# A change to a kernel

A Trainium2 kernel in raw Bass. Each change is traced through the code before it is run; then its result is given, and at the end why.

## The inputs

From the reference program:

~~~python
D_MODEL = 1024
BATCH = 1
SEQ = 256
DEPTH = 2
CHUNK = 64
N_A_LAYERS = DEPTH // 2
N_B_LAYERS = DEPTH - N_A_LAYERS
N_DENSE_LAYERS = (DEPTH + 1) // 2
N_MOE_LAYERS = DEPTH // 2
A_HEADS = 8
A_HEAD_DIM = D_MODEL // A_HEADS
A_WIDTH = A_HEADS * A_HEAD_DIM
A_CONV = 4
A_IN_COLS = 4 * A_WIDTH + 2 * A_HEADS
B_Q_HEADS = 16
B_KV_HEADS = 4
B_HEAD_DIM = 64
B_GROUP = B_Q_HEADS // B_KV_HEADS
WINDOW = 128
WINDOW_CHUNKS = WINDOW // CHUNK
BAND = (WINDOW_CHUNKS + 1) * CHUNK
REL_BUCKETS = 32
REL_MAX_DIST = 128
D_FF = 2816
N_EXPERTS = 8
TOP_K = 2
D_FF_EXPERT = 3584
MOE_BLOCK = 256
EPS = 1e-6
kernel_name = "hybrid_yoco_deltanet_swa_sink_moe"
_drawn_inputs = setup_inputs
def setup_inputs(seed: int = 0) -> dict:
    key = jax.random.key(seed)
    ks = iter(jax.random.split(key, 32))
    f32 = jnp.float32
    def nrm(shape, scale):
        return jax.random.normal(next(ks), shape, f32) * scale
    def gain(shape):
        return 1.0 + nrm(shape, 0.02)
    dt = jnp.exp(jax.random.uniform(next(ks), (N_A_LAYERS, A_HEADS), f32,
                                    math.log(1e-3), math.log(1e-1)))
    return {
        "x": nrm((BATCH, SEQ, D_MODEL), 1.0),
        "attn_norm_w": gain((DEPTH, D_MODEL)),
        "ffn_norm_w": gain((DEPTH, D_MODEL)),
        "a_w_in": nrm((N_A_LAYERS, D_MODEL, A_IN_COLS), D_MODEL ** -0.5),
        "a_conv_w": nrm((N_A_LAYERS, A_CONV, 3 * A_WIDTH), A_CONV ** -0.5),
        "a_a_log": jnp.log(jax.random.uniform(next(ks), (N_A_LAYERS, A_HEADS), f32, 1.0, 16.0)),
        "a_dt_bias": dt + jnp.log(-jnp.expm1(-dt)),
        "a_onorm_w": gain((N_A_LAYERS, A_HEAD_DIM)),
        "a_w_out": nrm((N_A_LAYERS, A_WIDTH, D_MODEL), A_WIDTH ** -0.5),
        "kv_norm_w": gain((D_MODEL,)),
        "w_kv": nrm((D_MODEL, 2 * B_KV_HEADS * B_HEAD_DIM), D_MODEL ** -0.5),
        "b_w_q": nrm((N_B_LAYERS, D_MODEL, B_Q_HEADS * B_HEAD_DIM), D_MODEL ** -0.5),
        "b_sinks": nrm((N_B_LAYERS, B_Q_HEADS), 0.5),
        "b_w_o": nrm((N_B_LAYERS, B_Q_HEADS * B_HEAD_DIM, D_MODEL), (B_Q_HEADS * B_HEAD_DIM) ** -0.5),
        "rel_bias": nrm((REL_BUCKETS, B_Q_HEADS), 0.5),
        "ffn_w_gate": nrm((N_DENSE_LAYERS, D_MODEL, D_FF), D_MODEL ** -0.5),
        "ffn_w_up": nrm((N_DENSE_LAYERS, D_MODEL, D_FF), D_MODEL ** -0.5),
        "ffn_w_down": nrm((N_DENSE_LAYERS, D_FF, D_MODEL), D_FF ** -0.5),
        "moe_router": nrm((N_MOE_LAYERS, D_MODEL, N_EXPERTS), D_MODEL ** -0.5),
        "moe_w_gate": nrm((N_MOE_LAYERS, N_EXPERTS, D_MODEL, D_FF_EXPERT), D_MODEL ** -0.5),
        "moe_w_up": nrm((N_MOE_LAYERS, N_EXPERTS, D_MODEL, D_FF_EXPERT), D_MODEL ** -0.5),
        "moe_w_down": nrm((N_MOE_LAYERS, N_EXPERTS, D_FF_EXPERT, D_MODEL), D_FF_EXPERT ** -0.5),
        "final_norm_w": gain((D_MODEL,)),
    }
def setup_inputs(seed=0):
    import zlib
    import numpy as np
    out = dict(_drawn_inputs(seed))
    spreads = {}
    factors = {'kv_norm_w': 4.477, 'b_sinks': 40.213, 'final_norm_w': 7.971}
    for name, (base, spread) in spreads.items():
        noise = np.random.default_rng([zlib.crc32(name.encode()), seed]).standard_normal(out[name].shape)
        drawn = base * np.exp(spread * noise) if base else spread * noise
        out[name] = __import__('jax').numpy.asarray(drawn.astype(out[name].dtype))
    for name, factor in factors.items():
        out[name] = (out[name] * factor).astype(out[name].dtype)
    return out
~~~

## The kernel

This version passes the check below. Parts that the changes do not touch are left out, as marked.

~~~python
import math
from contextlib import ExitStack
import numpy as np
import concourse.bass as bass
from concourse import mybir
F32 = mybir.dt.float32
F32R = mybir.dt.float32r
I32 = mybir.dt.int32
U32 = mybir.dt.uint32
ALU = mybir.AluOpType
ACT = mybir.ActivationFunctionType
AX = mybir.AxisListType
P = 128
T, D = 256, 1024
NT, KT = T // P, D // P
C = 64
NC = T // C
# ... lines 18 to 25 left out
FF, FS = 2816, 256
E, TOPK = 8, 2
FE, ES = 3584, 512
NF, NE = FF // FS, FE // ES
BLOCK = 128
OVER = TOPK * T // (BLOCK + 1)
ITEMS = E + OVER
EPS = 1e-6
LEVELS = 6
def bucket_table():
    rel = np.arange(RELS) - (2 * C + C - 1)
    nb = BUCKETS // 2
    exact = nb // 2
    dist = np.abs(rel)
    far = np.maximum(dist, 1).astype(np.float32)
    large = exact + (np.log(far / np.float32(exact)) / np.float32(math.log(MAX_DIST / exact))
                     * np.float32(nb - exact)).astype(np.int32)
    large = np.minimum(large, nb - 1)
    return np.where(rel > 0, nb, 0) + np.where(dist < exact, dist, large)
def constants():
    parts, at, off = [], {}, 0
    def add(name, a):
        nonlocal off
        full = np.zeros((P, a.shape[1]), np.float32)
        full[:a.shape[0]] = a
        at[name] = (off, a.shape[1])
        off += a.shape[1]
        parts.append(full)
    r = np.arange(P)
    same = (r[:, None] // C) == (r[None, :] // C)
# ... lines 56 to 61 stand in the diff
    add("upto", same & (r[:, None] <= r[None, :]))
    add("chunk_ones", same)
    for par in range(2):
        add(f"chunk{par}", np.broadcast_to(r[:, None] // C == par, (P, P)))
# ... lines 66 to 68 left out
    add("iota", np.broadcast_to(r[None, :], (P, P)))
# ... lines 70 to 75 left out
    hot = np.zeros((BUCKETS, RELS + 1))
    hot[bucket_table(), np.arange(RELS)] = 1.0
    add("bucket_hot", hot)
    return np.ascontiguousarray(np.concatenate(parts, axis=1).astype(np.float32)), at
class Chain:
    def __init__(self, eng, sem):
        self.eng, self.sem, self.base, self.n = eng, sem, 0, 0
# ... lines 83 to 92 left out
def trunk(nc, ins, consts, cat, out):
    ctx = ExitStack()
    with ctx:
        def sb(name, shape, dt=F32):
            return ctx.enter_context(nc.sbuf_tensor(name, shape, dt))
        def sem(name):
            return ctx.enter_context(nc.semaphore(name))
        slot0 = -(-nc.sbuf_base // 64) * 64
        slot_space = sb("slot_space", [P, 3 * KT * 512 + 16])
        slot = [nc.alloc_sbuf_tensor_at(f"weights{k}", [P, KT * 512], F32, offset=slot0 + 4 * k * KT * 512)
                for k in range(3)]
        h = sb("h", [P, NT, D])
        xt0 = -(-nc.sbuf_base // 64) * 64
        xt_space = sb("xt_space", [P, KT * T + 16])
        xt = nc.alloc_sbuf_tensor_at("xt", [P, KT, T], F32, offset=xt0)
        xn0 = -(-nc.sbuf_base // 64) * 64
        xn_space = sb("xn_space", [P, NT * D + 16])
        xn = nc.alloc_sbuf_tensor_at("xn", [P, NT, D], F32, offset=xn0)
        rows = [sb(f"norm_row{k}", [P, D]) for k in range(2)]
        cst = sb("cst", [P, consts.shape[1]])
        sm = sb("sm", [P, 832])
        router = sb("router", [P, KT, E])
# ... lines 115 to 120 stand in the diff
            return nc.alloc_sbuf_tensor_at(name, [P, words], F32R, offset=at)
        whi = [rounded(f"weights_hi{k}", 4096, ws0 + 4 * o_) for k, o_ in enumerate((20480, 16384, 8192))]
        wlo = [rounded(f"weights_lo{k}", 4096, ws0 + 4 * o_) for k, o_ in enumerate((24576, 12288, 4096))]
# ... lines 124 to 126 left out
        x0h = rounded("qkv_x_hi", KT * T, ws0 + 4 * 24064)
        x0l = rounded("qkv_x_lo", KT * T, xn0)
        hTh = rounded("hidden_hi", 512, ws0 + 4 * 1024)
        hTl = rounded("hidden_lo", 512, ws0 + 4 * 1536)
        xth = rounded("x_hi", KT * T, xt0)
        xtl = rounded("x_lo", KT * T, ws0 + 4 * 2048)
# ... lines 133 to 138 stand in the diff
            return cst[:, o:o + n]
        def view(t, off, *dims):
            n = 1
            for d in dims:
                n *= d
            v = t[:, off:off + n]
            if len(dims) == 2:
                return v.rearrange("p (a b) -> p a b", b=dims[1])
            if len(dims) == 3:
                return v.rearrange("p (a b c) -> p a b c", b=dims[1], c=dims[2])
            return v
# ... lines 150 to 154 left out
        d4 = [view(s, 0, 4, D) for s in slot]
        kq = view(ws, 0, 2, H, T)
        vT = view(ws, 4096, H, T)
        conv = view(ws, 6144, 2, T)
        sq = view(ws, 6656, 2, H, T)
# ... lines 160 to 178 left out
        S = view(ws, 27136, H, DH)
# ... lines 180 to 185 left out
        qT2 = view(ws, 2048, PAIRS, T)
        kT2 = view(ws, 4096, KVH, T)
        kN = view(ws, 14336, 2, T)
        vS = view(ws, 5120, NT, T)
        biasR = view(ws, 6144, PAIRS, BAND)
        bias = view(ws, 7680, PAIRS, BAND)
        sc = [view(ws, 9216 + 2048 * k, PAIRS, T) for k in range(2)]
        pT = [view(ws, 13312 + 512 * k, 4, P) for k in range(2)]
        Pm = view(ws, 2048, NT, P)
# ... lines 195 to 200 stand in the diff
        alog = view(sm, 120, 8)
        dtb = view(sm, 128, 8)
        beta = view(sm, 136, NT, 8)
# ... lines 204 to 208 left out
        kbs = view(sm, 280, NU)
        ssq = view(sm, 712, 2, NU)
        rkq = view(sm, 744, 2, NU)
# ... lines 212 to 217 stand in the diff
        sink = view(sm, 344, PAIRS)
        mxa = view(sm, 352, PAIRS)
        den = view(sm, 368, PAIRS)
# ... lines 221 to 229 left out
        wgt = view(sm, 492, NT, 8)
        pos = view(sm, 508, NT, 8)
# ... lines 232 to 236 left out
        ei = view(sm, 566, ITEMS + 1)
        posi = view(sm, 600, NT, ITEMS + 1)
        wi = view(sm, 640, NT, ITEMS + 2)
        posc = view(sm, 690, NT)
# ... lines 241 to 248 left out
        s_ss, s_rstd, s_xn, s_tp = sem("s_ss"), sem("s_rstd"), sem("s_xn"), sem("s_tp")
# ... lines 250 to 252 left out
        s_h = sem("s_h")
# ... lines 254 to 280 left out
            sem(n) for n in ("s_sc", "s_scb", "s_sub", "s_exp", "s_esk", "s_p", "s_pt", "s_pTc", "s_pv", "s_oT2"))
        s_aw = sem("s_aw")
        s_router, s_log, s_gd, s_ge, s_selr, s_posmm, s_items = (
# ... lines 284 to 289 stand in the diff
        s_out = sem("s_out")
        s_first, s_first_f = sem("s_first"), sem("s_first_f")
        PRE = [3, 3, 3]
# ... lines 293 to 302 left out
        moe = Mlp(m_g, m_u, m_t, m_d, m_act, m_hid, m_hT, m_hTl, NF, KT * ES)
# ... lines 304 to 309 left out
        def _(sp):
            sp.dma_start(h[:, :, :], ins["x"][0].rearrange("(t p) d -> p t d", p=P)).then_inc(s_x, 16)
            def load(k, dst, src, free=None, count=0):
                if free is not None:
                    sp.wait_ge(free, count)
                sp.dma_start(dst, src).then_inc(loaded[k], 16)
            sp.wait_ge(s_const, 16)
# ... lines 317 to 326 left out
            df = view(slot[2], 0, 2, D)
            def ffn_gu(k, w, s, free, count):
                load(k, gf[k], w[:, bass.ds(s * FS, FS)].rearrange("(k p) n -> p k n", p=P), free, count)
            def ffn_d(s, free, count):
                load(2, df, wd[bass.ds(s * FS, FS), :].rearrange("(k p) n -> p k n", p=P), free, count)
            ffn_gu(1, wu, 0, s_gate_mm, 4)
            sp.dma_start(first_gate, cols(wg, 0, FS)).then_inc(s_first_f, 16)
# ... lines 334 to 336 left out
            with sp.Fori(2, NF) as s:
# ... lines 338 to 345 left out
            sp.wait_ge(f_g, NF)
            sp.dma_start(view(first_chunk, 0, KT, ES), cols(mg[0], 0, ES)).then_inc(s_first, 16)
            load(0, g8[0], cols(ins["b_w_o"][0], 0, 512), s_vmm2, 1)
            load(1, g8[1], cols(ins["b_w_o"][0], 512, 512), s_qmm, 2)
# ... lines 350 to 355 stand in the diff
            def e_load(i, e, e1, last):
                def gu(k, w, x, f, s):
                    load(k, g8[k], w[bass.ds(x, 1), :, bass.ds(f * ES, ES)].rearrange("e (k p) n -> p (e k) n", p=P),
                         w_lo[k], s * 2 + 2 * NF)
                def dn(f, s):
                    load(2, d4[2],
                         md[bass.ds(e, 1), bass.ds(f * ES, ES), :].rearrange("e (k p) n -> p (e k) n", p=P),
                         w_lo[2], s * 2 + 2 * NF)
                with sp.Fori(2, NE) as f:
                    gu(0, mg, e, f, i * NE + f)
                    gu(1, mu, e, f, i * NE + f)
                    dn(f - 1, i * NE + (f - 1))
                if not last:
                    gu(0, mg, e1, 0, i * NE + NE)
                    gu(1, mu, e1, 0, i * NE + NE)
                dn(NE - 1, i * NE + (NE - 1))
                if not last:
                    gu(0, mg, e1, 1, i * NE + (NE + 1))
                    gu(1, mu, e1, 1, i * NE + (NE + 1))
                    load(2, d4[2],
                         md[bass.ds(e1, 1), 0:ES, :].rearrange("e (k p) n -> p (e k) n", p=P),
                         w_lo[2], i * (2 * NE) + (2 * NE + 2 * NF))
            with sp.Fori(0, n_more) as i:
                e = sp.value_load(e_item[0:1, bass.ds(i, 1)], min_val=0, max_val=E - 1)
                e1 = sp.value_load(e_item[0:1, bass.ds(i + 1, 1)], min_val=0, max_val=E - 1)
                e_load(i, e, e1, False)
            e = sp.value_load(e_item[0:1, bass.ds(n_more, 1)], min_val=0, max_val=E - 1)
            e_load(n_more, e, e, True)
            for t in range(NT):
                sp.wait_ge(s_xn, 2 * 5 + t + 1)
                sp.dma_start(out[0, t * P:(t + 1) * P, :], xn[:, t, :]).then_inc(s_out, 16)
            sp.wait_ge(s_out, 16 * NT)
        @block.gpsimd
        def _(pool):
# ... lines 390 to 398 left out
            half2 = K("minus_half")
            def norm_rstd(k):
                for t in range(NT):
                    pool.wait_ge(s_ss, 2 * k + t + 1)
                    rstd(rs[:, k, t:t + 1], ss[:, k, t:t + 1], half2[:, 0:1], s_rstd, 1.0 / D)
# ... lines 404 to 406 left out
            for c in range(1, 6):
                pool.wait_ge(q_hi, 2 * c)
                w_ = slice(2048, 4096)
                pool.tensor_tensor(qlo[c % 3][:, w_], slot[c % 3][:, w_], qhi[(c + 1) % 2][:, w_].bitcast(F32),
                                   ALU.subtract).then_inc(q_lop, 1)
# ... lines 412 to 415 left out
            pool.tensor_tensor(dbeta, many(K("eye64"), NU), wide(brk, C), ALU.mult).then_inc(s_dbeta, 1)
            pool.wait_ge(s_rkq, 1)
            pool.tensor_tensor(drq, many(K("eye64"), NU), wide(rkq[:, 1, :], C), ALU.mult).then_inc(s_dbeta, 1)
# ... lines 419 to 421 left out
            xg = xn[:, :, :].rearrange("p t (h d) -> p (t h) d", d=DH)
# ... lines 423 to 427 left out
            for k in range(1, 5):
                norm_rstd(k)
                if k == 1:
                    pool.wait_ge(s_browc, 1)
                    pool.dma_start(bias_rows.ap(), view(ws, 18432, RELS + 1)[0:QH, :]).then_inc(s_bdram, 16)
                    pool.wait_ge(s_bdram, 16)
                    for hp in range(2):
# ... lines 435 to 440 stand in the diff
            link = Chain(act, ach)
            names = [ins["attn_norm_w"][0:1, :], ins["ffn_norm_w"][0:1, :], None,
                     ins["attn_norm_w"][1:2, :], ins["ffn_norm_w"][1:2, :], None]
            names[2] = ins["kv_norm_w"].rearrange("(a n) -> a n", a=1)
            names[5] = ins["final_norm_w"].rearrange("(a n) -> a n", a=1)
            def row_load(k):
                if k >= 2:
                    act.wait_ge(s_xn, 2 * (k - 2) + 2)
                act.dma_start(rows[k % 2][:, :], names[k].to_broadcast([P, D])).then_inc(s_row[k % 2], 16)
            def squares(k, h_done=None, base=0, tiles=range(NT)):
                for t in tiles:
                    if h_done is not None:
# ... lines 453 to 456 left out
            def turned(k, groups=range(4)):
                if k not in NATIVE:
                    for g in groups:
                        t, q = divmod(g, 2)
                        act.wait_ge(s_tp, 4 * k + g + 1)
                        act.activation(view(xth, 0, KT, T)[:, 4 * q:4 * q + 4, t * P:(t + 1) * P],
                                       bank[6 + q][:, :].rearrange("p (a b) -> p a b", b=P),
                                       ACT.Copy).then_inc(s_xth, 1)
                    return
                for g in (0, 2):
                    act.wait_ge(s_tp, 4 * k + g + 1)
                    act.activation(xt[:, 0:4, (g // 2) * P:(g // 2 + 1) * P],
                                   bank[6][:, :].rearrange("p (a b) -> p a b", b=P), ACT.Copy).then_inc(s_xta, 1)
            xt_junk = view(ws, 0, D)
# ... lines 471 to 474 left out
            act.dma_start(wtail, w_in[0][:, 4 * D:4 * D + 16].rearrange("(k p) n -> p k n", p=P)).then_inc(s_tlin, 16)
# ... lines 476 to 480 left out
            for t in range(NT):
                act.wait_ge(s_xta, t + 1)
                act.wait_ge(s_xtv, t + 1)
                act.activation(view(x0h, 0, KT, T)[:, :, t * P:(t + 1) * P], xt[:, :, t * P:(t + 1) * P],
                               ACT.Copy).then_inc(s_x0h, 1)
            def q_round(c):
# ... lines 487 to 489 left out
                for j in range(2):
                    w_ = slice(2048 * j, 2048 * j + 2048)
                    act.activation(qhi[(c + 1) % 2][:, w_], slot[c % 3][:, w_], ACT.Copy).then_inc(q_hi, 1)
# ... lines 493 to 502 left out
            act.activation(beta, tail[:, :, 0:8], ACT.Exp, scale=-1.0).then_inc(s_bexp, 1)
# ... lines 504 to 507 left out
            act.activation(nx, nx, ACT.Ln, bias=K("one")).then_inc(s_soft, 1)
# ... lines 509 to 528 left out
            for lv in range(1, LEVELS):
                for g in range(2):
                    n = 2 * lv + g
                    act.wait_ge(s_X, n + 1)
                    act.activation(xs[:, g * 8:(g + 1) * 8, :], bank[g][:, :].rearrange("p (a b) -> p a b", b=C),
                                   ACT.Copy).then_inc(s_xs, 1)
            for g in range(2):
                act.wait_ge(s_wmm, g + 1)
                for par in range(2):
                    act.activation(wT[:, 8 * g:8 * g + 8, par, :], bank[2 + par][:, :].rearrange("p (a b) -> p a b", b=C),
                                   ACT.Copy).then_inc(s_w, 1)
# ... lines 540 to 552 left out
            for g in range(4):
                act.wait_ge(s_otp, g + 1)
                act.activation(xt[:, 4 * (g % 2):4 * (g % 2) + 4, (g // 2) * P:(g // 2 + 1) * P],
                               bank[(5, 7, 0, 1)[g]][:, :].rearrange("p (a b) -> p a b", b=P),
                               ACT.Copy).then_inc(s_ot, 1)
            def w_round(m, k, s, freed=None, count=0):
# ... lines 559 to 563 left out
                for j in range(2):
                    act.activation(whi[k][:, j * n:(j + 1) * n], slot[k][:, j * n:(j + 1) * n],
                                   ACT.Copy).then_inc(w_hi[k], 1)
            w_round(ffn, 1, 0)
            act.wait_ge(s_first_f, 16)
            for j in range(2):
                act.activation(view(whi[0], 1024 * j, 4, FS), first_gate[:, 4 * j:4 * j + 4, :],
                               ACT.Copy).then_inc(w_hi[0], 1)
# ... lines 572 to 581 left out
            def hid_round(m, s):
                act.wait_ge(m.t, s + 1)
                act.activation(hTh[:, :], bank[2][:, :], ACT.Copy).then_inc(m.hT, 1)
            def rounds(m, s, extra=None, more=True, down=True):
                silu(m, s)
                hid_round(m, s - 1)
                if more:
                    w_round(m, 0, s + 1, m.g, s + 1)
                    w_round(m, 1, s + 1, m.u, s + 1)
                if extra is not None:
                    extra()
                if down:
                    w_round(m, 2, s, m.d, s)
# ... lines 595 to 603 left out
            squares(2, s_h, 4)
# ... lines 605 to 607 left out
            act.activation(kN.rearrange("p a b -> p (a b)"), bank[0][:, :], ACT.Copy).then_inc(s_kT, 1)
            kT4 = kT2.rearrange("p (j par) t -> p j par t", par=2)
            own, other = (view(bank[b], 0, 2, T) for b in (0, 1))
            for par in range(2):
                act.activation(kT4[par * C:par * C + C, :, par, :], own[par * C:par * C + C, :, :], ACT.Copy)
            act.wait_ge(s_kmm, 2)
            for par in range(2):
                a = act.activation(kT4[C - par * C:P - par * C, :, par, :], other[C - par * C:P - par * C, :, :],
                                   ACT.Copy)
# ... lines 617 to 620 left out
            for g in range(4):
                act.wait_ge(s_qmm, g + 1)
                act.activation(qT2[:, 2 * g:2 * g + 2, :], bank[3 + g % 2][:, :].rearrange("p (a b) -> p a b", b=T),
                               ACT.Copy, scale=HD ** -0.5).then_inc(s_qT, 1)
# ... lines 625 to 630 left out
            for n in range(NC):
                for g in range(PAIRS // 2):
# ... lines 633 to 640 left out
                    if nk == 1 or w == P:
                        act.activation(dst[0:w, 0:2 * nk, :], src[0:w, 0:2 * nk, :], ACT.Copy).then_inc(s_pTc, 2)
                    else:
                        act.activation(dst[:, 0:2, :], src[:, 0:2, :], ACT.Copy).then_inc(s_pTc, 1)
                        act.activation(dst[0:w, 2:4, :], src[0:w, 2:4, :], ACT.Copy).then_inc(s_pTc, 1)
            act.wait_ge(s_first, 16)
            for j in range(2):
                w_ = slice(2048 * j, 2048 * j + 2048)
                act.activation(whi[0][:, w_], first_chunk[:, w_], ACT.Copy).then_inc(w_hi[0], 1)
            squares(4, s_h, 8)
            turned(4)
            w_round(moe, 1, 0)
            act.wait_ge(s_gd, 1)
            act.activation(gt[:, :, 1], gt[:, :, 1], ACT.Exp).then_inc(s_ge, 1)
            def gathered(n):
# ... lines 656 to 671 stand in the diff
                if not last:
                    rounds(moe, s0 + NE, extra=lambda: out_half(i))
            gathered(0)
            silu(moe, 0, True)
            w_round(moe, 0, 1, m_g, 1)
            w_round(moe, 1, 1, m_u, 1)
            w_round(moe, 2, 0)
            act.wait_ge(s_items, 1)
            n_more = act.value_load(n_item[0:1, 0:1], min_val=E - 1, max_val=ITEMS - 1)
            with act.Fori(0, n_more) as i:
                e_pass(i, False)
# ... lines 683 to 690 stand in the diff
            link = Chain(dve, vch)
            def norm_x(k, t):
                if t == 0:
                    dve.wait_ge(s_row[k % 2], 16 * (k // 2 + 1))
                dve.wait_ge(s_rstd, 2 * k + t + 1)
                dve.scalar_tensor_tensor(out=xn[:, t, :], in0=h[:, t, :], scalar=rs[:, k, t:t + 1],
                                         in1=rows[k % 2][:, :], op0=ALU.mult, op1=ALU.mult).then_inc(s_xn, 1)
# ... lines 698 to 710 left out
            def convolve(ct):
# ... lines 712 to 715 left out
                link(dve.tensor_scalar(dst, src[:, 0:T], cw[:, 72 + ct:73 + ct], None, ALU.mult))
                for sh in range(1, CONV):
                    w = (CONV - 1 - sh) * 24 + ct
                    i_ = dve.scalar_tensor_tensor(out=dst[:, sh:T], in0=src[:, 0:T - sh], scalar=cw[:, w:w + 1],
                                                  in1=dst[:, sh:T], op0=ALU.mult, op1=ALU.add)
# ... lines 721 to 724 left out
                if ct == 0:
                    for t in range(NT):
                        dve.wait_ge(s_x0h, t + 1)
                        v = lambda x: view(x, 0, KT, T)[:, :, t * P:(t + 1) * P]
                        dve.tensor_tensor(v(x0l), xt[:, :, t * P:(t + 1) * P], v(x0h).bitcast(F32),
                                          ALU.subtract).then_inc(s_x0l, 1)
                if ct % 4 == 0 and ct < 20:
                    c = ct // 4 + 1
                    dve.wait_ge(q_hi, 2 * c - 1)
                    dve.tensor_tensor(qlo[c % 3][:, 0:2048], slot[c % 3][:, 0:2048],
                                      qhi[(c + 1) % 2][:, 0:2048].bitcast(F32), ALU.subtract).then_inc(q_lo, 1)
# ... lines 736 to 755 left out
            dve.tensor_tensor(lgtri, many(K("tri"), NU), wide(lgf, C), ALU.mult).then_inc(s_lgtri, 1)
# ... lines 757 to 802 left out
            for lv in range(LEVELS):
                for g in range(2):
# ... lines 805 to 807 left out
                    dve.tensor_tensor(um[:, us, :], U[:, us, :], many(K(f"level{lv}"), 8), ALU.mult).then_inc(s_um, 1)
                if lv == 0:
                    dve.wait_ge(s_um, 2)
                for g in range(2):
                    us = slice(8 * g, 8 * g + 8)
                    if lv == 0:
                        link(dve.tensor_tensor(tT[:, us, :], eye, um[:, us, :], ALU.subtract))
                        dve.wait_ge(s_X, g + 1)
                        dve.tensor_tensor(tm[:, us, :], eye, bank[g][:, :].rearrange("p (a b) -> p a b", b=C),
                                          ALU.subtract).then_inc(s_T, 1)
                    else:
# ... lines 819 to 824 left out
                        dve.tensor_tensor(t_, t_, half_cols(bank[[4, 6][g]][:, :].rearrange("p (a b) -> p a b", b=C),
                                                            lv, 1), ALU.subtract).then_inc(s_T, 1)
# ... lines 827 to 842 left out
            for n in range(NC):
# ... lines 844 to 848 left out
                for q in range(2):
                    dve.tensor_tensor(vnew[r, 4 * q:4 * q + 4, :], u[r, t * H + 4 * q:t * H + 4 * q + 4, :],
                                      bank[q][r, :].rearrange("p (a b) -> p a b", b=DH), ALU.subtract).then_inc(s_v, 1)
# ... lines 852 to 876 left out
            def add_h(t, sem_in, base, banks, first):
                for q in range(2):
                    dve.wait_ge(sem_in, base + 2 * t + q + 1)
                    hs = h[:, t, q * 512:q * 512 + 512]
                    dve.tensor_tensor(hs, hs, bank[banks[2 * t + q]][:, :], ALU.add).then_inc(s_h, 1)
                dve.wait_ge(s_h, first + 2 * t + 2)
            def w_rest(m, k, s):
                n = m.cols // 2
                for j in range(2):
                    dve.wait_ge(w_hi[k], s * 2 + (2 * m.first + j + 1))
                    c = slice(j * n, j * n + n)
                    dve.tensor_tensor(wlo[k][:, c], slot[k][:, c], whi[k][:, c].bitcast(F32),
                                      ALU.subtract).then_inc(w_lo[k], 1)
            def x_rest(t):
                for q in range(2):
                    dve.wait_ge(s_xth, 2 * t + q + 1)
                    v = lambda x: view(x, 0, KT, T)[:, 4 * q:4 * q + 4, t * P:(t + 1) * P]
                    dve.tensor_tensor(v(xtl), bank[6 + q][:, :].rearrange("p (a b) -> p a b", b=P),
                                      v(xth).bitcast(F32), ALU.subtract).then_inc(s_xtl, 1)
            w_rest(ffn, 1, 0)
            for j in range(2):
                dve.wait_ge(w_hi[0], j + 1)
                dve.tensor_tensor(view(wlo[0], 1024 * j, 4, FS), first_gate[:, 4 * j:4 * j + 4, :],
                                  view(whi[0], 1024 * j, 4, FS).bitcast(F32), ALU.subtract).then_inc(w_lo[0], 1)
# ... lines 901 to 912 left out
            def hid_rest(m, s):
                dve.wait_ge(m.hT, s + 1)
                dve.tensor_tensor(hTl[:, :], bank[2][:, :], hTh[:, :].bitcast(F32), ALU.subtract).then_inc(m.hTl, 1)
            def rests(m, s, extra=None, more=True, down=True):
                hid_rest(m, s - 1)
                if more:
                    w_rest(m, 0, s + 1)
                hidden(m, s)
                if more:
                    w_rest(m, 1, s + 1)
                if extra is not None:
                    extra()
                if down:
                    w_rest(m, 2, s)
# ... lines 927 to 932 left out
            rests(ffn, NF - 1, more=False, down=False)
# ... lines 934 to 954 left out
            for n in range(NC):
# ... lines 956 to 973 left out
                link(dve.tensor_tensor(esk, sink, mxa, ALU.subtract))
                dve.tensor_tensor(s_[:, :, k0:k1], s_[:, :, k0:k1], wide(mxa, L), ALU.subtract).then_inc(s_sub, 1)
# ... lines 976 to 983 left out
            heads_out(NC - 1)
            link(dve.memset(ei, 0.0))
            link(dve.memset(posi, -1.0))
# ... lines 987 to 994 stand in the diff
                dve.tensor_tensor(wlo[0][:, w_], first_chunk[:, w_], whi[0][:, w_].bitcast(F32),
                                  ALU.subtract).then_inc(w_lo[0], 1)
            for t in range(NT):
# ... lines 998 to 1000 left out
            w_rest(moe, 1, 0)
# ... lines 1002 to 1007 left out
            dve.tensor_tensor(gt[:, :, 1], top8[:, :, 1], top8[:, :, 0], ALU.subtract).then_inc(s_gd, 1)
# ... lines 1009 to 1012 left out
            io8 = many(K("iota")[:, 0:8], NT)
# ... lines 1014 to 1018 left out
            link(dve.tensor_tensor(wgt, oh1, oh2, ALU.add))
            dve.wait_ge(s_posmm, 1)
            link(dve.scalar_tensor_tensor(out=pos, in0=view(bank[4], 0, NT, 8), scalar=1.0, in1=sel,
                                          op0=ALU.add, op1=ALU.mult))
# ... lines 1023 to 1032 stand in the diff
                    c = slice(q * 512, (q + 1) * 512)
                    dve.tensor_tensor(xel[:, c], bank[5 + q][:, :], xeh[:, c].bitcast(F32),
# ... lines 1035 to 1064 stand in the diff
            for k in range(1, 8):
                link(dve.tensor_tensor(rank[:, k:k + 1], rank[:, k - 1:k], over[:, k - 1:k], ALU.add))
            link(dve.tensor_copy(ei[:, 0:8], K("iota")[:, 0:8]))
            link(dve.tensor_copy(posi[:, :, 0:8], pos))
            link(dve.tensor_copy(wi[:, :, 1:9], wgt))
            for k in range(OVER):
                link(dve.tensor_scalar(ohk, rank, float(k), None, ALU.is_equal))
                link(dve.tensor_tensor(ohk, ohk, over, ALU.mult))
                link(dve.tensor_tensor(cntx, ohk, K("iota")[:, 0:8], ALU.mult))
                link(dve.tensor_reduce(ei[:, 8 + k:9 + k], cntx, AX.X, ALU.add))
                link(dve.tensor_tensor(tmp8, pos, many(ohk, NT), ALU.mult))
                link(dve.tensor_reduce(posi[:, :, 8 + k], tmp8, AX.X, ALU.add))
                link(dve.tensor_tensor(tmp8, wgt, many(ohk, NT), ALU.mult))
                link(dve.tensor_reduce(wi[:, :, 9 + k], tmp8, AX.X, ALU.add))
            link(dve.tensor_scalar(posi[:, :, 8:8 + OVER], posi[:, :, 8:8 + OVER], float(-BLOCK), None, ALU.add))
            link(dve.tensor_copy(e_item[0:1, :], ei[0:1, :]))
            link(dve.tensor_scalar(nover, nover, float(E - 1), None, ALU.add))
            dve.tensor_copy(n_item[0:1, :], nover[0:1, :]).then_inc(s_items, 1)
            dve.wait_ge(s_items, 1)
            n_more = dve.value_load(n_item[0:1, 0:1], min_val=E - 1, max_val=ITEMS - 1)
            w_rest(moe, 0, 1)
            hidden(moe, 0, True)
            w_rest(moe, 1, 1)
            w_rest(moe, 2, 0)
            with dve.Fori(0, n_more) as i:
                link.loop(i, 2)
                e_pass(i, False)
            link.end(n_more)
# ... lines 1093 to 1102 stand in the diff
            ident = K("ident")
            def turn(k, tiles=range(NT)):
                for t in tiles:
                    pe.wait_ge(s_xn, 2 * k + t + 1)
                    for q in range(2):
# ... lines 1108 to 1111 left out
                        for j in range(4):
                            kt = 4 * q + j
                            m = pe.transpose(bank[6 + q][:, j * P:(j + 1) * P], xn[:, t, kt * P:(kt + 1) * P], ident)
# ... lines 1115 to 1125 left out
            pe.transpose(bank[7][:, 0:96], convrow[0:96, :], ident[0:96, 0:96]).then_inc(s_cwt, 1)
            tail = view(bank[5], 0, NT, 16)
            pe.wait_ge(s_tlin, 16)
            for t in range(NT):
                for kt in range(KT):
                    m = pe.matmul(tail[:, t, :], xt[:, kt, t * P:(t + 1) * P], wtail[:, kt, :],
                                  start=kt == 0, stop=kt == KT - 1)
# ... lines 1133 to 1137 left out
            def qkv(c):
# ... lines 1139 to 1144 left out
                for j in range(4):
# ... lines 1146 to 1149 left out
                    for kt in range(KT):
                        dst, first, last = bank[ct % 2][:, 0:T], kt == 0, kt == KT - 1
                        if c:
                            wh, wl = view(qhi[(c + 1) % 2], 0, KT, 512), view(qlo[c % 3], 0, KT, 512)
                            m = product(dst, wh[:, kt, col], wl[:, kt, col], view(x0h, 0, KT, T)[:, kt, :],
                                        view(x0l, 0, KT, T)[:, kt, :], first, last)
# ... lines 1156 to 1325 left out
            def project(t, slots, counts, banks, done, halves=range(2)):
                for q in halves:
                    pe.wait_ge(loaded[slots[q]], 16 * counts[q])
# ... lines 1329 to 1353 left out
            def f_proj(k, s, done, free):
                pe.wait_ge(w_lo[k], s * 2 + 2)
                pe.wait_ge(free, s)
# ... lines 1357 to 1382 left out
            pe.wait_ge(s_h, 4)
# ... lines 1384 to 1454 left out
            def values(n):
# ... lines 1456 to 1460 left out
                for g in range(4):
# ... lines 1462 to 1464 left out
                    for kk in range(nk):
                        rows_ = w if kk == nk - 1 else P
                        for j in range(2):
                            m = pe.transpose(bank[6 + m_ % 2][0:rows_, (2 * kk + j) * P:(2 * kk + j + 1) * P],
                                             sc[n % 2][:, 2 * g + j, kk * P:kk * P + rows_], ident)
# ... lines 1470 to 1500 left out
            for t in range(NT):
                for kt in range(KT):
                    m = pe.matmul(bank[3][:, t * E:(t + 1) * E], xt[:, kt, t * P:(t + 1) * P], router[:, kt, :],
                                  start=kt == 0, stop=kt == KT - 1)
            m.then_inc(s_log, 1)
            pe.wait_ge(s_selr, 1)
            pe.matmul(bank[4][:, 0:8], K("before"), sel[:, 0, :], start=True, stop=True)
            pe.matmul(bank[4][:, 8:16], K("ones"), sel[:, 0, :], start=True, stop=False)
# ... lines 1509 to 1515 stand in the diff
                        for t in range(NT):
# ... lines 1517 to 1533 stand in the diff
            eh, el = view(xeh, 0, KT, P), view(xel, 0, KT, P)
            def e_proj(k, s, done, free=None):
                if free is not None:
                    pe.wait_ge(free, s)
                wh, wl = view(whi[k], 0, KT, ES), view(wlo[k], 0, KT, ES)
                for kt in range(KT):
                    if kt % 4 == 0:
                        pe.wait_ge(w_lo[k], s * 2 + (2 * NF + kt // 4 + 1))
                    m = product(bank[k][:, :], eh[:, kt, :], el[:, kt, :], wh[:, kt, :], wl[:, kt, :],
                                kt == 0, kt == KT - 1)
                m.then_inc(done, 1)
            def e_turn(s):
                pe.wait_ge(m_hid, s + 1)
                for j in range(4):
                    m = pe.transpose(bank[2][:, j * P:(j + 1) * P], hid[:, j * P:(j + 1) * P], ident)
                m.then_inc(m_t, 1)
            def e_down(s, start, stop):
                pe.wait_ge(m_hTl, s + 1)
                wh, wl = view(whi[2], 0, 4, D), view(wlo[2], 0, 4, D)
# ... lines 1553 to 1560 left out
            def e_step(s, between=None, start=False, stop=False):
                e_proj(0, s, m_g, m_act)
                e_turn(s - 1)
                e_proj(1, s, m_u, m_hid)
                if between is not None:
                    between()
                e_down(s - 1, start, stop)
# ... lines 1568 to 1585 stand in the diff
                else:
# ... lines 1587 to 1593 stand in the diff
            pe.wait_ge(s_items, 1)
            n_more = pe.value_load(n_item[0:1, 0:1], min_val=E - 1, max_val=ITEMS - 1)
            with pe.Fori(0, n_more) as i:
# ... lines 1597 to 1603 stand in the diff
    nc = bacc.Bacc("TRN2", target_bir_lowering=False, num_devices=1)
    arrays, aps = {}, {}
    for n, a in inputs.items():
        a = np.ascontiguousarray(a)
        arrays["in_" + n] = a
        aps[n] = nc.dram_tensor("in_" + n, a.shape, mybir.dt.from_np(a.dtype), kind="ExternalInput").ap()
    table, at = constants()
    arrays["in_consts"] = table
    consts = nc.dram_tensor("in_consts", table.shape, F32, kind="ExternalInput").ap()
    out = nc.dram_tensor("out", (1, T, D), F32, kind="ExternalOutput").ap()
    trunk(nc, aps, consts, at, out)
    return run(nc, [arrays], core_ids=[0]).results[0]["out"]
~~~

## The check

Each version is built for the chip and then run in the instruction-level simulator with its race detector on. The run must end, and the outputs must be finite and agree with the reference within bounds. A version can fail by a data race, a semaphore race, a deadlock, NaN or inf, wrong values, a read of memory that it has not written, or a refusal by the build. The simulator fills memory that was never written with NaN and refuses most reads of bytes that still belong to an earlier tile.

## Change 1, to the kernel above

~~~diff
--- before.py
+++ after.py
@@ -56,6 +56,8 @@
     j, i = (r % C)[:, None], np.arange(C)[None, :]
     add("ident", np.eye(P))
     add("one", np.ones((P, 1)))
+    add("token", r[:, None] + np.array([[-T, P - T]]))
+    add("spare_row", T + r[:, None])
     add("minus_half", np.full((P, 2 * NU), -0.5))
     add("ones", np.ones((P, P)))
     add("later", same & (r[:, None] > r[None, :]))
@@ -115,6 +117,7 @@
         e_item = sb("e_item", [1, ITEMS + 1], I32)
         n_item = sb("n_item", [1, 1], I32)
         top_idx = sb("top_idx", [P, NT, 8], U32)
+        slot_row = [sb(f"slot_row{k}", [P, 1], U32) for k in range(2)]
         ws0 = -(-nc.sbuf_base // 64) * 64
         ws = nc.alloc_sbuf_tensor_at("ws", [P, 28672], F32, offset=ws0)
         def rounded(name, words, at):
@@ -133,6 +136,8 @@
         xeh = rounded("expert_x_hi", KT * P, xt0)
         xel = rounded("expert_x_lo", KT * P, xt0 + 4 * KT * P)
         bank = [ctx.enter_context(nc.psum_tensor(f"bank{k}", [P, 512], F32)) for k in range(8)]
+        xn_rows = nc.dram_tensor("xn_rows", (T + P, D), F32, kind="Internal").ap()
+        h_rows = nc.dram_tensor("h_rows", (T + P, D), F32, kind="Internal").ap()
         bias_rows = nc.dram_tensor("bias_rows", (QH, RELS + 1), F32, kind="Internal")
         def K(name):
             o, n = cat[name]
@@ -195,6 +200,8 @@
         PT = view(ws, 2304, T)
         ye = view(ws, 2560, D)
         sel = view(ws, 3584, NT, E)
+        slot_rhs = view(ws, 3600, NT, 2)
+        xg_e = xn[:, 0, :]
         ss = view(sm, 0, 6, NT)
         rs = view(sm, 12, 6, NT)
         cw = view(sm, 24, CONV * 24)
@@ -212,6 +219,7 @@
         brk = view(sm, 776, NU)
         kds = view(sm, 792, NU)
         egq = view(sm, 808, NU)
+        w_next, w_now = view(sm, 824, 1), view(sm, 825, 1)
         sso = view(sm, 296, NU)
         rso = view(sm, 312, NU)
         sinkrow = view(sm, 328, QH)
@@ -284,6 +292,9 @@
             sem(n) for n in ("s_router", "s_log", "s_gd", "s_ge", "s_selr", "s_posmm", "s_items"))
         m_P, m_gath, m_X, m_Pt, m_PT = (sem(n) for n in ("m_P", "m_gath", "m_X", "m_Pt", "m_PT"))
         m_Xl = sem("m_Xl")
+        s_rows, m_slot, m_next, m_now = (sem(n) for n in ("s_rows", "m_slot", "m_next", "m_now"))
+        s_hback = sem("s_hback")
+        m_rows, m_added, m_turn, m_free = (sem(n) for n in ("m_rows", "m_added", "m_turn", "m_free"))
         m_g, m_u, m_t, m_d = (sem(n) for n in ("m_g", "m_u", "m_t", "m_d"))
         m_hTl = sem("m_hTl")
         m_act, m_hid, m_hT, m_y, m_sc, m_h = (sem(n) for n in ("m_act", "m_hid", "m_hT", "m_y", "m_sc", "m_h"))
@@ -350,6 +361,14 @@
             load(2, d4[2], md[0][0:ES, :].rearrange("(k p) n -> p k n", p=P), s_qmm, 4)
             load(0, g8[0], cols(mg[0], ES, ES), s_aw, 3)
             load(1, g8[1], cols(mu[0], 0, ES), s_aw, 4)
+            for t in range(NT):
+                sp.wait_ge(s_h, 8 + 2 * t + 2)
+                sp.dma_start(h_rows[t * P:(t + 1) * P, :], h[:, t, :]).then_inc(s_rows, 16)
+            sp.dma_start(h_rows[T:T + P, :], h[:, 0, :]).then_inc(s_rows, 16)
+            for t in range(NT):
+                sp.wait_ge(s_xn, 2 * 4 + t + 1)
+                sp.dma_start(xn_rows[t * P:(t + 1) * P, :], xn[:, t, :]).then_inc(s_rows, 16)
+            sp.dma_start(xn_rows[T:T + P, :], xn[:, 0, :]).then_inc(s_rows, 16)
             load(1, g8[1], cols(mu[0], ES, ES), w_lo[1], 2 * NF + 2)
             sp.wait_ge(s_items, 1)
             n_more = sp.value_load(n_item[0:1, 0:1], min_val=E - 1, max_val=ITEMS - 1)
@@ -435,6 +454,25 @@
                         pool.dma_start(biasR[hp * C:(hp + 1) * C, :, :],
                                        bass.AP(tensor=bias_rows, offset=hp * (RELS + 1),
                                                ap=[[1, C], [2 * (RELS + 1), PAIRS], [1, BAND]])).then_inc(s_bR, 16)
+            pool.sem_inc(m_free, 1)
+            pool.wait_ge(s_rows, 16 * 6)
+            pool.wait_ge(s_items, 1)
+            n_more = pool.value_load(n_item[0:1, 0:1], min_val=E - 1, max_val=ITEMS - 1)
+            with pool.Fori(0, n_more) as i:
+                pool.wait_ge(m_next, i * 2 + 4)
+                pool.sem_inc(m_turn, 1)
+                pool.indirect_dma_start(out=xg_e, out_offset=None, in_=xn_rows[:, :],
+                                        in_offset=bass.IndirectOffsetOnAxis(ap=slot_row[0][:, 0:1], axis=0),
+                                        compute_op=ALU.bypass).then_inc(m_rows, 16)
+                pool.wait_ge(m_y, i * 2 + 2)
+                pool.wait_ge(m_now, i + 1)
+                pool.sem_inc(m_turn, 1)
+                pool.indirect_dma_start(out=h_rows[:, :],
+                                        out_offset=bass.IndirectOffsetOnAxis(ap=slot_row[1][:, 0:1], axis=0),
+                                        in_=ye, in_offset=None, compute_op=ALU.add).then_inc(m_added, 16)
+                pool.wait_ge(m_added, i * 16 + 16)
+                pool.sem_inc(m_free, 1)
+            pool.dma_start(h[:, :, :], h_rows[0:T, :].rearrange("(t p) d -> p t d", p=P)).then_inc(s_hback, 16)
             norm_rstd(5)
         @block.scalar
         def _(act):
@@ -656,16 +694,21 @@
                 for q in range(2):
                     act.wait_ge(m_gath, n * 2 + (q + 1))
                     act.activation(xeh[:, q * 512:(q + 1) * 512], bank[5 + q][:, :], ACT.Copy).then_inc(m_X, 1)
-            def turned_back(i):
-                act.wait_ge(m_Pt, i + 1)
+            def turned_back():
+                act.wait_ge(m_Pt, 1)
                 act.activation(PT, bank[7][:, 0:T], ACT.Copy).then_inc(m_PT, 1)
-            def out_half(i):
+            def out_half(i, last=False):
                 act.wait_ge(m_d, i * NE + NE)
-                act.activation(ye[:, 0:512], bank[3][:, :], ACT.Copy).then_inc(m_y, 1)
+                act.wait_ge(m_free, i + 1)
+                if last:
+                    act.activation(ye[:, 0:512], bank[3][:, :], ACT.Copy).then_inc(m_y, 1)
+                else:
+                    act.wait_ge(m_now, i + 1)
+                    act.activation(ye[:, 0:512], bank[3][:, :], ACT.Copy, scale=w_now).then_inc(m_y, 1)
             def e_pass(i, last):
                 s0 = i * NE
                 rounds(moe, s0 + 1)
-                rounds(moe, s0 + 2, extra=lambda: turned_back(i))
+                rounds(moe, s0 + 2, extra=turned_back if last else None)
                 with act.Fori(3, NE - 1) as f:
                     rounds(moe, s0 + f)
                 rounds(moe, s0 + (NE - 1), extra=None if last else lambda: gathered(i + 1), more=not last, down=not last)
@@ -683,8 +726,8 @@
             e_pass(n_more, True)
             hid_round(moe, n_more * NE + (NE - 1))
             w_round(moe, 2, n_more * NE + (NE - 1), m_d, n_more * NE + (NE - 1))
-            out_half(n_more)
-            act.wait_ge(m_h, n_more * 4 + 8)
+            out_half(n_more, True)
+            act.wait_ge(m_h, 4)
             squares(5)
         @block.vector
         def _(dve):
@@ -987,8 +1030,6 @@
             link(dve.memset(wi, 0.0))
             link(dve.memset(rank, 0.0))
             link(dve.memset(wcur, 0.0))
-            dve.memset(ye, 0.0).then_inc(m_y, 2)
-            dve.memset(PT, 0.0).then_inc(m_PT, 1)
             for j in range(2):
                 dve.wait_ge(w_hi[0], 2 * NF + j + 1)
                 w_ = slice(2048 * j, 2048 * j + 2048)
@@ -1023,10 +1064,25 @@
             link(dve.tensor_scalar(pos, pos, -1.0, None, ALU.add))
             for t in range(NT):
                 dve.tensor_scalar(Pm[:, t, :], K("iota"), pos[:, t, 0:1], None, ALU.is_equal).then_inc(m_P, 1)
+            dve.tensor_tensor(slot_rhs[:, :, 0], K("token"), pos[:, :, 0], ALU.subtract).then_inc(m_P, 1)
+            dve.tensor_copy(slot_rhs[:, :, 1], wgt[:, :, 0]).then_inc(m_P, 1)
             def one_hot(n):
+                dve.wait_ge(m_slot, n)
                 link(dve.tensor_copy(posc, posi[:, :, bass.ds(n, 1)].rearrange("p a b -> p (a b)")))
                 for t in range(NT):
                     dve.tensor_scalar(Pm[:, t, :], K("iota"), posc[:, t:t + 1], None, ALU.is_equal).then_inc(m_P, 1)
+                dve.tensor_tensor(slot_rhs[:, :, 0], K("token"), posc, ALU.subtract).then_inc(m_P, 1)
+                dve.tensor_copy(slot_rhs[:, :, 1:2], wi[:, :, bass.ds(n + 1, 1)]).then_inc(m_P, 1)
+            def slots(n):
+                dve.wait_ge(m_slot, n + 1)
+                dve.tensor_tensor(slot_row[0][:, 0:1], bank[7][:, 0:1], K("spare_row"), ALU.add).then_inc(m_next, 1)
+                dve.tensor_copy(w_next, bank[7][:, 1:2]).then_inc(m_next, 1)
+            def advance(i):
+                dve.wait_ge(m_free, i + 1)
+                dve.wait_ge(m_next, i * 2 + 2)
+                link(dve.tensor_copy(slot_row[1][:, 0:1], slot_row[0][:, 0:1]))
+                dve.tensor_copy(w_now, w_next).then_inc(m_now, 1)
+                dve.wait_ge(m_now, i + 1)
             def gathered(n):
                 for q in range(2):
                     dve.wait_ge(m_X, n * 2 + (q + 1))
@@ -1035,30 +1091,35 @@
                                       ALU.subtract).then_inc(m_Xl, 1)
             def scattered(n, half_):
                 if half_ == 0:
+                    dve.wait_ge(s_hback, 16)
                     link(dve.tensor_copy(wcur, wi[:, :, bass.ds(n, 1)].rearrange("p a b -> p (a b)")))
                 for t in range(NT):
                     q = 2 * half_ + t
-                    dve.wait_ge(m_sc, n * 4 + (q + 1))
+                    dve.wait_ge(m_sc, q + 1)
                     hs = h[:, t, half_ * 512:half_ * 512 + 512]
                     dve.scalar_tensor_tensor(out=hs, in0=bank[5 + q % 2][:, :], scalar=wcur[:, t:t + 1], in1=hs,
                                              op0=ALU.mult, op1=ALU.add).then_inc(m_h, 1)
-            def out_half(i):
+            def out_half(i, last=False):
                 dve.wait_ge(m_d, i * NE + NE)
-                dve.tensor_copy(ye[:, 512:D], bank[4][:, :]).then_inc(m_y, 1)
+                if last:
+                    dve.wait_ge(m_free, i + 1)
+                    dve.tensor_copy(ye[:, 512:D], bank[4][:, :]).then_inc(m_y, 1)
+                else:
+                    dve.tensor_scalar(ye[:, 512:D], bank[4][:, :], w_now, None, ALU.mult).then_inc(m_y, 1)
             def e_pass(i, last):
                 s0 = i * NE
                 def second():
-                    scattered(i, 1)
-                    dve.wait_ge(m_Pt, i + 1)
-                    one_hot(i + 1)
-                rests(moe, s0 + 1, extra=lambda: scattered(i, 0))
-                rests(moe, s0 + 2, extra=second)
+                    advance(i)
+                    slots(i + 1)
+                rests(moe, s0 + 1, extra=None if last else lambda: one_hot(i + 1))
+                rests(moe, s0 + 2, extra=None if last else second)
                 with dve.Fori(3, NE - 1) as f:
                     rests(moe, s0 + f)
                 rests(moe, s0 + (NE - 1), extra=None if last else lambda: gathered(i + 1), more=not last, down=not last)
                 if not last:
                     rests(moe, s0 + NE, extra=lambda: out_half(i))
             gathered(0)
+            slots(0)
             link(dve.tensor_copy(cnt, bank[4][:, 16:24]))
             link(dve.tensor_scalar(over, cnt, float(BLOCK), None, ALU.is_gt))
             link(dve.tensor_reduce(nover, over, AX.X, ALU.add))
@@ -1093,10 +1154,10 @@
             e_pass(n_more, True)
             hid_rest(moe, n_more * NE + (NE - 1))
             w_rest(moe, 2, n_more * NE + (NE - 1))
-            out_half(n_more)
+            out_half(n_more, True)
             for half_ in range(2):
                 scattered(n_more + 1, half_)
-            dve.wait_ge(m_h, n_more * 4 + 8)
+            dve.wait_ge(m_h, 4)
             norm_xn(5)
         @block.tensor
         def _(pe):
@@ -1509,7 +1570,7 @@
             pe.matmul(bank[4][:, 8:16], K("before"), sel[:, 1, :], start=False, stop=True)
             pe.matmul(bank[4][:, 16:24], K("ones"), sel[:, 0, :], start=True, stop=False)
             pe.matmul(bank[4][:, 16:24], K("ones"), sel[:, 1, :], start=False, stop=True).then_inc(s_posmm, 1)
-            def gather(n):
+            def first_gather():
                 for q in range(2):
                     for j in range(4):
                         kt = 4 * q + j
@@ -1517,17 +1578,32 @@
                             m = pe.matmul(bank[5 + q][:, j * P:(j + 1) * P], xn[:, t, kt * P:(kt + 1) * P],
                                           Pm[:, t, :], start=t == 0, stop=t == NT - 1)
                     m.then_inc(m_gath, 1)
-            def scatter(n, half_):
+            def slots(n, free=None):
+                pe.wait_ge(m_P, n * 4 + 4)
+                if free is not None:
+                    pe.wait_ge(m_next, free)
+                for t in range(NT):
+                    m = pe.matmul(bank[7][:, 0:2], Pm[:, t, :], slot_rhs[:, t, :], start=t == 0, stop=t == NT - 1)
+                m.then_inc(m_slot, 1)
+            def turn_rows(i):
+                pe.wait_ge(m_rows, i * 16 + 16)
+                for q in range(2):
+                    for j in range(4):
+                        kt = 4 * q + j
+                        m = pe.transpose(bank[5 + q][:, j * P:(j + 1) * P], xg_e[:, kt * P:(kt + 1) * P], ident)
+                    m.then_inc(m_gath, 1)
+            def scatter(i, half_):
                 if half_ == 0:
-                    pe.wait_ge(m_PT, n + 1)
-                    pe.wait_ge(m_y, n * 2 + 2)
+                    pe.wait_ge(m_PT, 1)
+                    pe.wait_ge(m_y, i * 2 + 2)
                 for t in range(NT):
                     q = 2 * half_ + t
                     if half_:
-                        pe.wait_ge(m_h, n * 4 + (q - 1))
+                        pe.wait_ge(m_h, q - 1)
                     pe.matmul(bank[5 + q % 2][:, :], PT[:, t * P:(t + 1) * P], ye[:, half_ * 512:(half_ + 1) * 512],
                               start=True, stop=True).then_inc(m_sc, 1)
             def turn_back(i):
+                pe.wait_ge(m_next, i * 2 + 2)
                 for t in range(NT):
                     m = pe.transpose(bank[7][:, t * P:(t + 1) * P], Pm[:, t, :], ident)
                 m.then_inc(m_Pt, 1)
@@ -1568,18 +1644,15 @@
             def e_pass(i, last):
                 s0 = i * NE
                 def second():
-                    scatter(i, 1)
-                    turn_back(i)
-                def ahead():
-                    for t in range(NT):
-                        pe.wait_ge(m_P, i * 2 + (NT + t + 1))
-                    pe.wait_ge(m_h, i * 4 + 4)
-                    gather(i + 1)
-                e_step(s0 + 1, lambda: scatter(i, 0), start=True)
+                    if last:
+                        turn_back(i)
+                    else:
+                        slots(i + 1, i * 2 + 2)
+                e_step(s0 + 1, start=True)
                 e_step(s0 + 2, second)
                 with pe.Fori(3, NE - 1) as f:
                     e_step(s0 + f)
-                e_step(s0 + (NE - 1), None if last else ahead)
+                e_step(s0 + (NE - 1), None if last else lambda: turn_rows(i))
                 if last:
                     e_turn(s0 + (NE - 1))
                     e_down(s0 + (NE - 1), False, True)
@@ -1587,7 +1660,8 @@
                     pe.wait_ge(m_Xl, i * 2 + 4)
                     e_step(s0 + NE, stop=True)
             pe.wait_ge(m_P, 2)
-            gather(0)
+            first_gather()
+            slots(0)
             pe.wait_ge(m_Xl, 2)
             e_proj(0, 0, m_g)
             e_proj(1, 0, m_u)
@@ -1597,7 +1671,7 @@
                 e_pass(i, False)
             e_pass(n_more, True)
             for half_ in range(2):
-                scatter(n_more + 1, half_)
+                scatter(n_more, half_)
 def kernel(**inputs):
     import concourse.bacc as bacc
     from concourse.bass_utils import run_bass_kernel_spmd as run
~~~

### Trace

1. The diff, hunk by hunk.
- Constants: `token` [P,2] = r − 256 and r − 128; `spare_row` = 256 + r.
- New SBUF `slot_row[0..1]` [P,1] U32; new DRAM `xn_rows`, `h_rows` [384,1024].
- `slot_rhs` = ws words 3600..3603; `xg_e` = `xn[:, 0, :]`; `w_next`, `w_now` = sm 824, 825.
- Ten new semaphores.
- SP stores h and xn into the DRAM tables, six DMAs on `s_rows`.
- Pool: loop of indirect gather into `xg_e` and indirect add-scatter of `ye` into `h_rows`, then `h` reloaded on `s_hback`.
- ACT: `turned_back` on the last item only; `out_half` scales by `w_now`; final wait `m_h` 4.
- DVE: memsets of `ye`, `PT` and their increments removed; four `m_P` increments per item; new `slots`, `advance`; `scattered` only at the end.
- PE: `slots` into bank 7, `turn_rows` into banks 5, 6; `scatter(n_more, ·)` at the end.

2. Sizes. NE = 7, OVER = 512 // 129 = 3, ITEMS = 11, `n_more` in 7..10. `sel` ends at word 3584 + 16 = 3600, so `slot_rhs` is clear of it; it lies inside `xtl` (2048..4095), as do `Pm`, `PT`, `ye`, and `xtl` belongs to the dense phase. `egq` with NU = 16 ends at 824; 825 < 832.

3. Are the slot indices right? `Pm[p,t,s]` = 1 when pos = s. The matmul `bank[7][:, 0:2]` gives, for slot s, the sum over (t,p) of Pm × (token − pos). For a filled slot pos = s, so column 0 = p + 128t − 256 − s. Adding `spare_row` 256 + s gives p + 128t, the token row. An empty slot gives 0 + 256 + s, a distinct spare row. Token 200 in slot 5: 72 − 128 − 5 + 261 = 200. Indices are unique in the scatter, which the Trainium skill, "DMA: Bandwidth & Descriptors", requires. Column 1 is the gate weight; `wi[:, :, n + 1]` matches `wi[:, :, 1:9] = wgt`, and for overflow item 8 + k it is `wi[:, :, 9 + k]`.

4. `m_P`, `m_slot`, `m_next`. After the first block `m_P` = 4; after `one_hot(n)` it is 4n + 4, which PE `slots(n)` awaits. `pe.wait_ge(m_P, 2)` covers the two `Pm` writes, first on the DVE queue. `one_hot(n)` waits `m_slot >= n`, so PE `slots(n-1)`, issued after `first_gather`, has finished reading `Pm` and `slot_rhs`. PE `slots(i+1, 2i+2)` waits until DVE `slots(i)` has read bank 7. `m_next` = 2n + 2 after DVE `slots(n)`: 2, 4, and 16 for n = 7.

5. Pool trip i. The gather waits `m_next >= 2i + 4`, so `slot_row[0]` holds item i + 1. Does it overwrite `xg_e` under a reader? For i = 0, `first_gather` precedes PE `slots(0)` and `slots(1)`, whose `m_slot` gates `m_next` = 4; the SP stores of `xn` are covered by `s_rows >= 96`. For i ≥ 1, `turn_rows(i-1)` precedes PE `slots(i+1)` in PE order. `m_rows` has one DMA in flight per trip, since `turn_rows(i)` must pass before `m_next` reaches 2i + 6.

6. Is `slot_row[0]` rewritten while gather i reads it? DVE `slots(i+2)` follows `gathered(i+1)`, which waits `m_X`, from `m_gath`, from `turn_rows(i)`, which waits `m_rows >= 16i + 16`. That chain closes it. `advance(i)` copies `slot_row[0]` under `link` before `slots(i+1)` writes it, and `dve.wait_ge(m_now, i + 1)` guards `w_next`.

7. `m_free`. It starts at 1 and becomes i + 2 after `pool.wait_ge(m_added, i * 16 + 16)`. `advance(i)` waits i + 1, so scatter i − 1 has finished with `slot_row[1]` and `ye`. DVE `out_half(i)` follows that wait; ACT `out_half(i)` waits `m_free` itself. `w_now` is rewritten in `advance(i+1)` only after scatter i, which needed both `out_half(i)` increments. No cycle arises: `out_half(i)` lies in pass i, `advance(i+1)` in pass i + 1.

8. Counts after the removed memsets. `m_y` now starts at 0 and reaches 2i + 2 after item i; Pool waits 2i + 2, and `scatter(n_more, 0)` waits 2·n_more + 2, 16 for n_more = 7. `m_PT`, `m_Pt` reach 1 once. `m_sc` and `m_h` run 1..4; `pe.wait_ge(m_h, q - 1)` for q = 2, 3 frees banks 5, 6. `PT` and `ye` are fully written before their first reads. `m_turn` is never awaited.

9. Last pass. `Pm` still holds item `n_more` from `one_hot(n_more)`; `turn_back` waits `m_next >= 2·n_more + 2` before writing bank 7. The unscaled `ye` is weighted by `wcur = wi[:, :, n_more + 1]`. `h` is reloaded after the last `m_added` wait, and `scattered` waits `s_hback >= 16`. Earlier readers of `h` (`squares(4)`, `norm_x(4)`, SP stores) precede `s_xn` and `s_rows >= 96`.

10. Banks 5, 6 in `turn_rows(i)`. Previous readers are ACT and DVE `gathered(i)`; PE waited `m_Xl >= 2i + 2` in pass i − 1, or `m_Xl >= 2` before the loop. The old `m_h` wait guarded reads that no longer occur in the loop.

11. Does `link.loop(i, 2)` still match? The old body had two links, in `scattered(i, 0)` and `one_hot`. The new body has `one_hot`'s `posc` copy and `advance`'s copy: two. The `Chain` lines are left out.

12. SP placement. The new waits `s_h >= 12` and `s_xn >= 10` come before `load(1, ..., w_lo[1], 2 * NF + 2)`, whose own wait is met later still, since `w_rest(moe, 1, 0)` follows the norm loop. `s_rows` is awaited only at its full 96. The SP read of `h[:, t, :]` waits `s_h` 10 and 12, consistent with `squares(4, s_h, 8)`.

13. Is Pool free in time? `norm_rstd(1..4)` run before the new block and `norm_rstd(5)` after it; `squares(5)` follows `m_h >= 4`, which needs `s_hback`, issued before `norm_rstd(5)`. The order holds.

14. Same-engine neighbours. `one_hot` reads `posc` after its link. The first-block `slot_rhs` writes read `pos` (linked) and `wgt` (linked). `link(dve.tensor_copy(posc, ...))` in trip n + 1 overwrites `posc` after waiting `m_slot >= n + 1`, which followed `m_P`. ACT reads `w_now` after `m_now >= i + 1`.

15. Operand legality. DVE `slots` has one PSUM input and writes SBUF, fp32 to U32 with values up to 383. The U32 copy is exact below 2^24. Accumulating and indirect DMAs are issued from GpSimd and touch no PSUM. Spare rows 256..383 of both tables are written by SP before use. The `slots` matmul has fp32 operands and a [128,2] output in one bank, `start` on t = 0.

16. Forecast. Every new count agrees with its producer, the index arithmetic yields token rows, and no read precedes its writer. The riskiest new access is the gather's read of `slot_row[0]` and write of `xg_e` against the next DVE `slots` and PE `turn_rows`; `pe.wait_ge(m_rows, i * 16 + 16)` with the `m_gath`, `m_X` chain closes it. The version is expected to pass.

Verdict before the run: it passes the check (chance of passing: 66 in 100).

### Result

The version passed the check. It also gave the right result on a Trainium2 chip.

## Why change 1 passed

A near version failed with a data race:

~~~text
RaceCondition: Single-core race (core 0)
WRITE(ws_54) without proper synchronization with prior op WRITE(slot_row0) which is DVE instruction #449, but this WRITE is only synchronized with DVE instructions through #448.
Prior Instruction I-2065 : DVE TensorTensor wait:S[m_slot]>=1 out=[dt.uint32@slot_row0_set:[[1, 128], [1, 1]]] in=[dt.float32@bank7_set:[[512, 128], [1, 1]], dt.float32@cst_set+131:[[2276, 128], [1, 1]]] op=AluOpType.add  update:S[m_next]++1
Current Instruction I-894 : ACT Activation wait:S[m_g]>=1 out=[dt.float32@ws_54_set:[[28672, 128], [1, 512]]] in=[dt.float32@bank0_set:[[512, 128], [1, 512]], 0, 1, 0] func=ActivationFunctionType.Silu  update:S[m_act]++1
~~~

From that version to this one (the hunks that bear on the fault; 6 others are left out):

~~~diff
--- before.py
+++ after.py
@@ -118,4 +118,5 @@
         n_item = sb("n_item", [1, 1], I32)
         top_idx = sb("top_idx", [P, NT, 8], U32)
+        slot_row = [sb(f"slot_row{k}", [P, 1], U32) for k in range(2)]
         ws0 = -(-nc.sbuf_base // 64) * 64
         ws = nc.alloc_sbuf_tensor_at("ws", [P, 28672], F32, offset=ws0)
@@ -136,5 +137,4 @@
         xel = rounded("expert_x_lo", KT * P, xt0 + 4 * KT * P)
         bank = [ctx.enter_context(nc.psum_tensor(f"bank{k}", [P, 512], F32)) for k in range(8)]
-        slot_row = [sb(f"slot_row{k}", [P, 1], U32) for k in range(2)]
         xn_rows = nc.dram_tensor("xn_rows", (T + P, D), F32, kind="Internal").ap()
         h_rows = nc.dram_tensor("h_rows", (T + P, D), F32, kind="Internal").ap()
~~~

The weakest place was the position of one allocation line. `ws` is placed by `nc.alloc_sbuf_tensor_at` at `ws0`, the rounded `nc.sbuf_base`. `slot`, `xt` and `xn` each have a reserving tensor (`slot_space`, `xt_space`, `xn_space`); `ws` has none. The rule comes from this code and from the message: a tensor made by `sb` after `ws` can share bytes with it.

The near version declared `slot_row` after `bank`. The message shows the overlap. I-894, the ACT Silu into 512 words of `ws`, likely its first words, writes bytes of `slot_row0` that I-2065, the first instruction of DVE `slots(0)`, also writes. The Silu waits only `m_g >= 1`. That increment comes from `e_proj(0, 0, m_g)`, behind `pe.wait_ge(m_Xl, 2)`, which reaches DVE `gathered(0)`, likely ending at #448. `slots(0)` is the next DVE code, #449, and nothing orders it against the Silu. A wait would not have helped, since the Silu output and the row indices would still overwrite each other (not run).

This version declares `slot_row = [sb(f"slot_row{k}", [P, 1], U32) ...]` before `ws0 = -(-nc.sbuf_base // 64) * 64`, so `ws` starts above both index tensors and the two writes share no byte. The chip run gave the right result as well.

The trace in hindsight. The trace's reasons hold, but it missed the closest risk: step 2 checked `slot_rhs`, `w_next` and `w_now` for overlap and never asked whether `slot_row` lies outside `ws`, which its declaration before `ws0` secures. Steps 3 to 8 carried the forecast; their index arithmetic and counts recount correctly. Step 1 is false in "Ten new semaphores": there are nine (4 + 1 + 4). Step 14 is off by one in its trip: the `posc` copy that waits `m_slot >= n + 1` belongs to `one_hot(n + 1)`, which runs in trip n, not trip n + 1; the ordering it argues still holds. Step 11 rested on the left-out `Chain` lines, step 12 on the left-out norm loop body, and step 2 on left-out uses of `xtl`. The pass settles those three for this version.

To carry over. When a change adds an `sb` tensor to a kernel that places tensors with `alloc_sbuf_tensor_at` from `nc.sbuf_base`, check that the new line stands before the base is read, or that a reserving tensor covers the placed range.
